# A change to a kernel

A Trainium2 kernel in Tile for eight cores. Each change is traced through the code before it is run; then its result is given, and at the end why.

## The inputs

From the reference program:

~~~python
D_MODEL = 1024
BATCH = 1
SEQ = 1024
DEPTH = 1
NSA_HEADS = 8
NSA_KV_GROUPS = 2
NSA_HEAD_DIM = 64
CMP_LEN = 32
CMP_STRIDE = 16
CMP_HIDDEN = 128
SLC_LEN = 64
N_SELECT = 16
WINDOW = 512
Q_BLOCK = 128
FORCE_SCORE = 1e4
HGRN_HEADS = 4
HGRN_KEY_DIM = 128
HGRN_VAL_DIM = 128
HGRN_CHUNK = 64
D_FF = -(-8 * D_MODEL // (3 * 256)) * 256
RMS_EPS = 1e-6
NSA_WIDTH = NSA_HEADS * NSA_HEAD_DIM
NSA_KV_WIDTH = NSA_KV_GROUPS * NSA_HEAD_DIM
HGRN_KEY_WIDTH = HGRN_HEADS * HGRN_KEY_DIM
HGRN_VAL_WIDTH = HGRN_HEADS * HGRN_VAL_DIM
MIX_WIDTH = NSA_WIDTH + HGRN_VAL_WIDTH
IN_SIZES = (NSA_WIDTH,) + (NSA_KV_WIDTH,) * 6 + (3 * NSA_HEADS, HGRN_KEY_WIDTH, HGRN_KEY_WIDTH, HGRN_VAL_WIDTH, HGRN_VAL_WIDTH)
IN_WIDTH = sum(IN_SIZES)
kernel_name = 'nsa_hgrn2_hybrid_layer'
_drawn_inputs = setup_float32
def setup_float32(seed: int = 0) -> dict:
    key = jax.random.key(0)
    k = jax.random.split(key, 17)
    f32 = jnp.float32
    dh = NSA_HEAD_DIM
    def nrm(kk, shape, scale):
        return jax.random.normal(kk, shape, f32) * scale
    return {
        'x': nrm(k[0], (BATCH, SEQ, D_MODEL), 1.0),
        'norm_mix': 1.0 + nrm(k[1], (DEPTH, D_MODEL), 0.02),
        'w_in': nrm(k[2], (DEPTH, D_MODEL, IN_WIDTH), D_MODEL ** -0.5),
        'q_norm': 1.0 + nrm(k[3], (DEPTH, dh), 0.02),
        'k_norm': 1.0 + nrm(k[4], (DEPTH, 3, dh), 0.02),
        'cmp_pos_k': nrm(k[5], (DEPTH, CMP_LEN, dh), 0.5),
        'cmp_pos_v': nrm(k[6], (DEPTH, CMP_LEN, dh), 0.5),
        'cmp_k_w1': nrm(k[7], (DEPTH, CMP_LEN * dh, CMP_HIDDEN), (CMP_LEN * dh) ** -0.5),
        'cmp_k_w2': nrm(k[8], (DEPTH, CMP_HIDDEN, dh), CMP_HIDDEN ** -0.5),
        'cmp_v_w1': nrm(k[9], (DEPTH, CMP_LEN * dh, CMP_HIDDEN), (CMP_LEN * dh) ** -0.5),
        'cmp_v_w2': nrm(k[10], (DEPTH, CMP_HIDDEN, dh), CMP_HIDDEN ** -0.5),
        'hgrn_lb_logits': nrm(k[11], (DEPTH + 1, HGRN_KEY_WIDTH), 0.5),
        'hgrn_o_norm': 1.0 + nrm(k[12], (DEPTH, HGRN_VAL_DIM), 0.02),
        'w_out': nrm(k[13], (DEPTH, MIX_WIDTH, D_MODEL), MIX_WIDTH ** -0.5),
        'norm_ffn': 1.0 + nrm(k[14], (DEPTH, D_MODEL), 0.02),
        'w_gate_up': nrm(k[15], (DEPTH, D_MODEL, 2 * D_FF), D_MODEL ** -0.5),
        'w_down': nrm(k[16], (DEPTH, D_FF, D_MODEL), D_FF ** -0.5),
    }
def setup_float32(seed=0):
    import zlib
    import numpy as np
    out = dict(_drawn_inputs(seed))
    spreads = {}
    factors = {'norm_mix': 4.07,
     'q_norm': 8.0,
     'k_norm': 8.0,
     'cmp_pos_k': 2.792,
     'hgrn_o_norm': 7.136,
     'norm_ffn': 13.1,
     'cmp_pos_v': 4.645}
    for name, (base, spread) in spreads.items():
        noise = np.random.default_rng([zlib.crc32(name.encode()), seed]).standard_normal(out[name].shape)
        drawn = base * np.exp(spread * noise) if base else spread * noise
        out[name] = jnp.asarray(drawn.astype(out[name].dtype))
    for name, factor in factors.items():
        out[name] = (out[name] * factor).astype(out[name].dtype)
    return out
def setup_inputs():
    return {k: jnp.asarray(v).astype(jnp.bfloat16) for k, v in setup_float32(0).items()}
~~~

## The kernel

This version passes the check below.

~~~python
import concourse.bass as bass
from concourse import mybir
bf = mybir.dt.bfloat16
f16 = mybir.dt.float16
f32 = mybir.dt.float32
u8 = mybir.dt.uint8
u16 = mybir.dt.uint16
ACT = mybir.ActivationFunctionType
ALU = mybir.AluOpType
AX = mybir.AxisListType
GROUPS = [list(range(8))]
NEG = -1.0e30
EPS = 1e-6
FMIN = 4.5e-5
def input_shard_spec():
    return {
        "x": (None, ("core_a", "core_b", "hbm"), None),
        "hgrn_lb_logits": (None, ("core_a", "core_b")),
        "hgrn_o_norm": (None, "hbm"),
    }
def after(tc, late, early, sync=True):
    cls = mybir.DependencyClass.Sync if sync else mybir.DependencyClass.NoSync
    tc.add_manual_dep(late.ins, early.ins.name, mybir.DependencyInfo(cls, mybir.DependencyReason.DATA), reason="order")
class Pinned:
    def __init__(self, tc, eng):
        self.tc, self.eng = tc, eng
    def __getattr__(self, name):
        f = getattr(self.eng, name)
        return lambda *a, **k: self.tc.keep_in_program_order(f(*a, **k))
def kernel(tc, ins, outs):
    nc = tc.nc
    V, S, G, T, SP = nc.vector, nc.scalar, nc.gpsimd, nc.tensor, nc.sync
    x = ins["x"][0]
    w_in = ins["w_in"][0].rearrange("(k p) n -> p k n", p=128)
    out = outs[0][0]
    wg_cm = tc.sbuf_pool(name="wgu", bufs=1)
    wpool = wg_cm.__enter__()
    pw_cm = tc.sbuf_pool(name="pwo", bufs=1, side="right")
    pw = pw_cm.__enter__()
    pc_cm = tc.sbuf_pool(name="pc", bufs=1)
    pc = pc_cm.__enter__()
    p0_cm = tc.sbuf_pool(name="p0", bufs=1)
    p0 = p0_cm.__enter__()
    p1_cm = tc.sbuf_pool(name="p1", bufs=1)
    p1 = p1_cm.__enter__()
    psA_cm = tc.psum_pool(name="psA", bufs=2)
    psA = psA_cm.__enter__()
    psW_cm = tc.psum_pool(name="psW", bufs=2)
    psW = psW_cm.__enter__()
    psB_cm = tc.psum_pool(name="psB", bufs=2)
    psB = psB_cm.__enter__()
    def pA(shape, dt=f32):
        return psA.tile(shape, dt, name="pa", tag="pa")
    def pB(shape, dt=f32):
        return psB.tile(shape, dt, name="pb", tag="pb")
    def pW(shape, dt=f32):
        return psW.tile(shape, dt, name="pw", tag="pw")
    wgu = wpool.tile([128, 7, 5632], bf, name="wgu")
    wo = pw.tile([128, 8, 1024], bf, name="wo")
    xs = pc.tile([128, 1024], bf, name="xs")
    SP.dma_start(out=xs[:], in_=x[:, :])
    prm = p1.tile([8, 128], bf, name="prm", offset=3072)
    S.dma_start(out=prm[:], in_=ins["norm_mix"][0].rearrange("(k p) -> k p", p=128))
    prm2 = p1.tile([37, 128], bf, name="prm2", offset=3328)
    V.memset(prm2[:], 1.0)
    wkvp = p1.tile([128, 8, 768], bf, name="wkvp", offset=8192)
    for q in range(2):
        SP.dma_start(out=wkvp[:, 4 * q:4 * q + 4, :], in_=w_in[:, 4 * q:4 * q + 4, 512:1280])
    pid = SP.partition_id()
    g4 = pid // 4
    h2 = pid // 2
    def colseg(dst, off, n):
        return SP.dma_start(out=dst, in_=w_in[:, :, bass.ds(off, n)])
    w5 = p1.tile([128, 8, 128], bf, name="w5", offset=0)
    w1t = p1.tile([128, 8, 64], bf, name="w1t", offset=2048)
    w4 = p1.tile([128, 8, 128], bf, name="w4", offset=6144)
    wkv = p1.tile([128, 32, 128], bf, name="wkv", offset=8192)
    wt = p1.tile([128, 8, 132], bf, name="wt", offset=42048)
    kvcT = p1.tile([128, 8, 128], f16, name="kvcT", offset=18432)
    colseg(w1t[:], pid * 64, 64)
    G.dma_start(out=prm2[0:32, 64:128], in_=ins["cmp_pos_k"][0])
    G.dma_start(out=prm2[0:32, 0:64], in_=ins["cmp_pos_v"][0])
    G.dma_start(out=prm2[32:34, :], in_=ins["hgrn_lb_logits"][:, :])
    G.dma_start(out=prm2[34:35, 0:64], in_=ins["q_norm"][:, :])
    G.dma_start(out=prm2[35:36, :].rearrange("o (a d) -> o a d", a=2), in_=ins["k_norm"][:, 1:3, :])
    G.dma_start(out=prm2[36:37, 0:64], in_=ins["k_norm"][0][0:1, :])
    on_b = p0.tile([128, 64], bf, name="on_b")
    nfb = pc.tile([128, 8], bf, name="nfb")
    wk2 = p0.tile([128, 64], bf, name="wk2")
    wv2 = p0.tile([128, 64], bf, name="wv2")
    def mid_loads(gate):
        for d in (
            colseg(w5[:], h2 * 128 + 1816, 128),
            colseg(w4[:], h2 * 128 + 1304, 128),
        ):
            after(tc, d, gate)
    def late_loads(gate):
        ds = [
            SP.dma_start(out=wkv[64:128], in_=ins["cmp_k_w1"][0].rearrange("(l p) h -> p l h", p=64)),
            SP.dma_start(out=wkv[0:64], in_=ins["cmp_v_w1"][0].rearrange("(l p) h -> p l h", p=64)),
            SP.dma_start(out=wk2[:], in_=ins["cmp_k_w2"][0]),
            SP.dma_start(out=wv2[:], in_=ins["cmp_v_w2"][0]),
            colseg(wt[:, :, 0:64], pid * 64 + 2328, 64),
            colseg(wt[:, :, 64:128], pid * 64 + 2840, 64),
            colseg(wt[:, :, 128:131], pid * 3 + 1280, 3),
            SP.dma_start(out=on_b[:], in_=ins["hgrn_o_norm"][:, :].partition_broadcast(128)),
            SP.dma_start(out=nfb[:], in_=ins["norm_ffn"][0].rearrange("(k p) -> p k", p=128)),
        ]
        wov = ins["w_out"][0]
        wgv = ins["w_gate_up"][0].rearrange("(k p) n -> p k n", p=128)
        for k in range(7):
            ds.append(SP.dma_start(out=wgu[:, k, :], in_=wgv[:, k, :]))
            if k == 5:
                ds.append(SP.dma_start(out=wo[:], in_=wov.rearrange("(k p) n -> p k n", p=128)))
        for q, d in enumerate(ds):
            after(tc, d, gate)
            if q:
                after(tc, d, ds[q - 1], False)
    idb = pc.tile([128, 128], bf, name="idb")
    G.memset(idb[:], 1.0)
    G.affine_select(out=idb[:], in_=idb[:], compare_op=ALU.is_equal, fill=0.0, base=0, pattern=[[-1, 128]], channel_multiplier=1)
    idh = p0.tile([128, 128], f16, name="idh")
    G.tensor_copy(idh[:], idb[:])
    epsc = pc.tile([128, 1], f32, name="epsc")
    V.memset(epsc[:], EPS)
    zt = p0.tile([128, 128], bf, name="zt")
    V.memset(zt[:], 0.0)
    def fill(n):
        ps = pW([128, 512])
        for _ in range(n):
            mm = T.matmul(ps[:], lhsT=zt[:], rhs=zt[:].unsqueeze(1).to_broadcast([128, 4, 128]), start=True, stop=True)
        return mm
    fill(9)
    S.preload_act_table_set("natural_log_exp_and_others")
    scr = p0.tile([128, 1024], bf, name="E", tag="E", bufs=5)
    ss = p0.tile([128, 1], f32, name="ss")
    S.activation(scr[:], xs[:], ACT.Square, accum_out=ss[:])
    rx1 = p0.tile([128, 1], f32, name="rx1")
    S.activation(ss[:], ss[:], ACT.Ln, scale=1.0 / 1024, bias=epsc[:])
    rstd = S.activation(rx1[:], ss[:], ACT.Exp, scale=-0.5)
    xh = p0.tile([128, 1024], f16, name="E", tag="E", bufs=5)
    V.tensor_scalar_mul(xh[:], xs[:], rx1[:])
    ptp = pB([128, 8], bf)
    T.transpose(ptp[:], prm[:], idb[0:8, 0:8])
    nmT = pc.tile([128, 8], f32, name="nmT")
    V.tensor_copy(nmT[:], ptp[:])
    xl_ = []
    xT = []
    for a in range(2):
        ptx = pB([128, 4, 128], f16)
        for k in range(4):
            T.transpose(ptx[:, k, :], xh[:, (4 * a + k) * 128:(4 * a + k + 1) * 128], idh[:])
        xl = p0.tile([128, 4, 128], f16, name="E", tag="E", bufs=5)
        V.tensor_tensor(xl[:], ptx[:], nmT[:, 4 * a:4 * a + 4].unsqueeze(2).to_broadcast([128, 4, 128]), ALU.mult)
        xl_.append(xl)
        xT.append(p1.tile([128, 8, 4, 128], f16, name=f"xT{a}", offset=21568 + 8192 * a))
    with tc.collective(replica_groups=GROUPS, shared_outs=[xT[0][:], xT[1][:]], sems=2) as cc:
        incs = []
        for a in range(2):
            incs.append(cc.remote_dma_broadcast_einops(xT[a][:].rearrange("p r k t -> p r (k t)"), xl_[a][:].rearrange("p k t -> p (k t)"), remote_sem=cc.sems[a], repeat="R p f -> S p R f"))
        for a in range(2):
            cc.wait_inc(cc.sems[a], incs[a], acquire=[xT[a][:]])
    mC = p0.tile([128, 128], bf, name="mC")
    V.memset(mC[:], 0.0)
    G.affine_select(out=mC[:], in_=mC[:], compare_op=ALU.is_ge, fill=NEG, base=0, pattern=[[-1, 128]], channel_multiplier=1)
    mE = p0.tile([128, 128], bf, name="mE")
    V.memset(mE[:], 0.0)
    G.affine_select(out=mE[:], in_=mE[:], compare_op=ALU.is_gt, fill=NEG, base=0, pattern=[[1, 128]], channel_multiplier=-1)
    mM = p0.tile([128, 8, 63], bf, name="mM")
    V.memset(mM[:], 0.0)
    G.affine_select(out=mM[:], in_=mM[:], compare_op=ALU.is_ge, fill=NEG, base=-31, pattern=[[128, 8], [-16, 63]], channel_multiplier=1)
    bd = p0.tile([128, 128], bf, name="bd")
    V.memset(bd[:], 0.0)
    V.memset(bd[0:64, 0:64], 1.0)
    V.memset(bd[64:128, 64:128], 1.0)
    mDf = p0.tile([128, 128], f32, name="E", tag="E", bufs=5)
    V.memset(mDf[:], 1.0)
    G.affine_select(out=mDf[:], in_=mDf[:], compare_op=ALU.is_ge, fill=0.0, base=0, pattern=[[1, 128]], channel_multiplier=-1)
    G.affine_select(out=mDf[:], in_=mDf[:], compare_op=ALU.is_ge, fill=0.0, base=0, pattern=[[-16, 8], [0, 16]], channel_multiplier=1)
    mD = p0.tile([128, 128], u8, name="mD")
    G.tensor_copy(mD[:], mDf[:])
    onec = p0.tile([128, 1], f32, name="onec")
    V.memset(onec[:], 1.0)
    qa = p0.tile([128, 1024], f16, name="qa")
    ksa = p0.tile([128, 1024], f16, name="ksa")
    kwa = p0.tile([128, 1024], f16, name="kwa")
    kca = p0.tile([128, 64], f16, name="kca")
    V.memset(qa[64:128, :], 0.0)
    for t, r, n in ((ksa, 0, 1024), (kwa, 1, 1024), (kca, 2, 64)):
        V.memset(t[64:128, :], 1.0)
        G.affine_select(out=t[64:128, :], in_=t[64:128, :], compare_op=ALU.is_equal, fill=0.0, base=-r, pattern=[[0, n]], channel_multiplier=1)
    VV = p0.tile([128, 8, 3, 65], bf, name="VV")
    V.memset(VV[:, :, :, 64:65], 1.0)
    vca = p0.tile([64, 65], bf, name="vca")
    V.memset(vca[:, 64:65], 1.0)
    pkv = pA([128, 1024])
    for k in range(8):
        for lo, hi in ((0, 512), (512, 768)):
            kvm = T.matmul(pkv[:, lo:hi], lhsT=xl_[k // 4][:, k % 4, :], rhs=wkvp[:, k, lo:hi], start=(k == 0), stop=(k == 7))
        if k == 4:
            kvmm = kvm
    kv = pkv[:, 0:768].rearrange("p (b g d) -> p b g d", b=6, g=2)
    ksw = kv[:, 2:6:2]
    sk = p0.tile([128, 2, 2, 64], f32, name="z", tag="z", bufs=3)
    S.activation(sk[:], ksw, ACT.Square)
    rk4 = p0.tile([128, 2, 2], f32, name="rk4")
    V.tensor_reduce(rk4[:], sk[:], axis=AX.X, op=ALU.add)
    S.activation(rk4[:], rk4[:], ACT.Ln, scale=1.0 / 64, bias=epsc[:])
    rstd = S.activation(rk4[:], rk4[:], ACT.Exp, scale=-0.5)
    kn = p1.tile([128, 2, 256], f16, name="kn", offset=20480)
    V.tensor_tensor(kn[:, :, 0:128].rearrange("p g (b d) -> p b g d", b=2), ksw, rk4[:].unsqueeze(3).to_broadcast([128, 2, 2, 64]), ALU.mult)
    S.activation(kn[:, :, 128:192], kv[:, 1], ACT.Copy)
    S.activation(kn[:, :, 192:256], kv[:, 0], ACT.Copy)
    ptp = pB([128, 37], bf)
    T.transpose(ptp[:], prm2[:], idb[0:37, 0:37])
    prT = p0.tile([128, 37], f32, name="prT")
    V.tensor_copy(prT[:], ptp[:])
    pos = p0.tile([128, 32], bf, name="pos")
    V.tensor_copy(pos[:], ptp[:, 0:32])
    V.tensor_scalar_mul(prT[0:64, 34:35], prT[0:64, 34:35], 0.125)
    gn1 = prT[0:64, 34:35]
    gn2 = prT[:, 35:36]
    gn0 = prT[0:64, 36:37]
    pk1 = p0.tile([128, 2, 4, 256], f16, name="z", tag="z", bufs=3)
    pk2 = p0.tile([128, 2, 4, 128], f16, name="E", tag="E", bufs=5)
    V.tensor_copy(pk1[:, :, 0, 128:192].bitcast(bf), kv[:, 3])
    V.tensor_copy(pk1[:, :, 0, 192:256].bitcast(bf), kv[:, 5])
    Tk = Pinned(tc, T)
    pf_ = pW([128, 512])
    for _ in range(8):
        Tk.matmul(pf_[:], lhsT=zt[:], rhs=zt[:].unsqueeze(1).to_broadcast([128, 4, 128]), start=True, stop=True)
    ptk = pB([128, 4, 128], f16)
    for g in range(2):
        for e in range(2):
            tr = Tk.transpose(ptk[:, g * 2 + e, :], kn[:, g, e * 128:(e + 1) * 128], idh[:])
    V.tensor_scalar_mul(pk1[:, :, 0, 0:128], ptk[:, 0:4:2, :], gn2)
    S.activation(pk2[:, :, 0, :], ptk[:, 1:4:2, :], ACT.Copy)
    for g in range(2):
        V.tensor_copy(pk1[:, g, 1:4, :], pk1[:, g, 0:1, :].to_broadcast([128, 3, 256]))
        V.tensor_copy(pk2[:, g, 1:4, :], pk2[:, g, 0:1, :].to_broadcast([128, 3, 128]))
    rk1 = p1.tile([128, 8, 256], f16, name="rk1", offset=37952)
    with tc.collective(replica_groups=GROUPS, shared_outs=[rk1[:], kvcT[:]], sems=2) as cc:
        i1 = cc.remote_dma_broadcast_einops(rk1[:].bitcast(u16), pk1[:].rearrange("p g q f -> p (g q) f").bitcast(u16), remote_sem=cc.sems[0], rearrange="R p S f -> S p R f")
        i2 = cc.remote_dma_broadcast_einops(kvcT[:], pk2[:].rearrange("p g q f -> p (g q) f"), remote_sem=cc.sems[1], rearrange="R p S f -> S p R f")
        cc.wait_inc(cc.sems[0], i1, acquire=[rk1[:]])
        cc.wait_inc(cc.sems[1], i2, acquire=[kvcT[:]])
    G.tensor_copy(ksa[0:64, :].rearrange("p (r t) -> p r t", r=8), rk1[0:64, :, 0:128])
    G.tensor_copy(kwa[0:64, :].rearrange("p (r t) -> p r t", r=8), rk1[64:128, :, 0:128])
    vcopy = G.tensor_copy(VV[:, :, 0:2, 0:64], rk1[:, :, 128:256].bitcast(bf).rearrange("p r (b d) -> p r b d", b=2))
    def xr(k, hh):
        return xT[k // 4][:, hh * 4:hh * 4 + 4, k % 4, :]
    mid_loads(kvmm)
    V, S, T, G = Pinned(tc, V), Pinned(tc, S), Pinned(tc, T), Pinned(tc, G)
    H0, H1 = slice(0, 512), slice(512, 1024)
    def proj_h(ps, w, hh):
        for k in range(8):
            T.matmul(ps[:, hh * 512:(hh + 1) * 512], lhsT=w[:, k, :], rhs=xr(k, hh), start=(k == 0), stop=(k == 7))
    lb = p0.tile([128, 1], f32, name="lb")
    oml = p0.tile([128, 1], f32, name="oml")
    nom = p0.tile([128, 1], f32, name="nom")
    fg = p0.tile([128, 1024], f32, name="fg")
    bx = p0.tile([128, 1025], f32, name="bx")
    b = bx[:, 1:1025]
    kk = p0.tile([128, 1024], bf, name="kk")
    qq = p0.tile([128, 1024], bf, name="qq")
    hq = p1.tile([128, 1024], f32, name="hq", offset=0)
    def ebuf():
        return p0.tile([128, 1024], bf, name="E", tag="E", bufs=5)
    def zbuf():
        return p0.tile([128, 1024], f32, name="z", tag="z", bufs=3)
    V.tensor_tensor(lb[:], prT[:, 33:34], prT[:, 32:33], ALU.subtract)
    V.tensor_scalar_min(lb[:], lb[:], 42.0)
    S.activation(lb[:], lb[:], ACT.Exp)
    V.tensor_scalar_add(lb[:], lb[:], 1.0)
    V.reciprocal(lb[:], lb[:])
    V.tensor_scalar_max(lb[:], lb[:], FMIN)
    V.tensor_scalar(oml[:], lb[:], -1.0, 1.0, op0=ALU.mult, op1=ALU.add)
    V.tensor_scalar_mul(nom[:], oml[:], -1.0)
    G.memset(bx[:, 0:1], 0.0)
    pq = pA([128, 1024])
    for k in range(8):
        for hh in range(2):
            mm = T.matmul(pq[:64, hh * 512:(hh + 1) * 512], lhsT=w1t[:, k, :], rhs=xr(k, hh), start=(k == 0), stop=(k == 7))
        if k == 4:
            late_loads(mm)
    sqt = ebuf()
    S.activation(sqt[:64], pq[:64], ACT.Square)
    tg = p0.tile([128, 1024], f16, name="tg", tag="tg", bufs=1)
    V.tensor_scalar_mul(tg[:64], pq[:64], gn1)
    pf = pA([128, 1024])
    proj_h(pf, w5, 0)
    lnt = zbuf()
    for hs in (H0, H1):
        pn = pB([128, 512])
        T.matmul(pn[:64], lhsT=bd[:64, :64], rhs=sqt[:64, hs], start=True, stop=True)
        S.activation(lnt[:64, hs], pn[:64], ACT.Ln, scale=1.0 / 64, bias=epsc[:64])
    V.tensor_scalar_max(fg[:, H0], pf[:, H0], -42.0)
    S.activation(fg[:, H0], fg[:, H0], ACT.Exp, scale=-1.0)
    rt = p0.tile([128, 1024], f16, name="E", tag="E", bufs=5)
    S.activation(rt[:64], lnt[:64], ACT.Exp, scale=-0.5)
    proj_h(pf, w5, 1)
    V.tensor_tensor(qa[0:64, :], tg[0:64, :], rt[0:64, :], ALU.mult)
    V.tensor_scalar_max(fg[:, H1], pf[:, H1], -42.0)
    l1 = zbuf()
    def logs(hs):
        S.activation(l1[:, hs], fg[:, hs], ACT.Ln, bias=1.0)
        S.activation(fg[:, hs], fg[:, hs], ACT.Ln, scale=lb[:], bias=1.0)
    def scan(hh):
        hs = slice(hh * 512, (hh + 1) * 512)
        V.tensor_tensor_scan(out=bx[:, 1 + hh * 512:513 + hh * 512], data0=fg[:, hs], data1=l1[:, hs], initial=bx[:, hh * 512:hh * 512 + 1], op0=ALU.add, op1=ALU.subtract)
    logs(H0)
    S.activation(fg[:, H1], fg[:, H1], ACT.Exp, scale=-1.0)
    scan(0)
    ph = pA([128, 1024])
    proj_h(ph, w4, 0)
    logs(H1)
    V.tensor_scalar_max(hq[:, H0], ph[:, H0], -42.0)
    S.activation(hq[:, H0], hq[:, H0], ACT.Exp, scale=-1.0)
    scan(1)
    sq = ebuf()
    S.activation(l1[:], l1[:], ACT.Exp, scale=-1.0)
    def zsub(view_b, ref, shape_pat, z=None, **kw):
        z = z or zbuf()
        G.tensor_tensor(z[:].rearrange(shape_pat, **kw), view_b, ref, ALU.subtract)
        return z
    b16 = b.rearrange("p (n c) -> p n c", c=16)
    b128 = b.rearrange("p (n c) -> p n c", c=128)
    s128 = bx[:, 0:1024].rearrange("p (n c) -> p n c", c=128)
    z16 = zsub(b16, b16[:, :, 7:8].to_broadcast([128, 64, 16]), "p (n c) -> p n c", c=16)
    z128 = zsub(b128, b128[:, :, 127:128].to_broadcast([128, 8, 128]), "p (n c) -> p n c", c=128)
    hb = p0.tile([128, 2], f32, name="hb")
    hx = p0.tile([128, 2, 63], f32, name="hx")
    phs = [pB([128, 64]), pB([128, 64])]
    rows = [slice(64, 128), slice(0, 64)]
    for l in range(32):
        for u in range(2):
            T.matmul(phs[u][:, 63:64], lhsT=wkv[rows[u], l, :], rhs=pos[rows[u], l:l + 1], start=(l == 0), stop=(l == 31))
    for l in range(32):
        for u in range(2):
            T.matmul(phs[u][:, 0:63], lhsT=wkv[rows[u], l, :], rhs=kvcT[rows[u]].rearrange("p r t -> p (r t)")[:, l:l + 993:16], start=(l == 0), stop=(l == 31))
    for u in range(2):
        V.tensor_copy(hb[:, u:u + 1], phs[u][:, 63:64])
        V.tensor_scalar_add(hx[:, u, :], phs[u][:, 0:63], hb[:, u:u + 1])
    h2t = p0.tile([128, 2, 63], f32, name="h2t")
    V.tensor_tensor(h2t[:], hx[:], hx[:], ALU.mult)
    V.tensor_scalar(h2t[:], h2t[:], 0.044715, 1.0, op0=ALU.mult, op1=ALU.add)
    V.tensor_tensor(h2t[:], h2t[:], hx[:], ALU.mult)
    V.tensor_scalar_max(h2t[:], h2t[:], -26.0)
    S.activation(h2t[:], h2t[:], ACT.Exp, scale=-1.5957691216057308)
    S.activation(h2t[:], h2t[:], ACT.Ln, bias=1.0)
    S.activation(h2t[:], h2t[:], ACT.Exp, scale=-1.0)
    e16p = ebuf()
    S.activation(e16p[:], z16[:], ACT.Exp)
    V.tensor_scalar(kk[:], l1[:], nom[:], oml[:], op0=ALU.mult, op1=ALU.add)
    sg = p0.tile([128, 8, 67], f32, name="sg")
    hg = p0.tile([128, 8, 67], f32, name="hg")
    sgg = p0.tile([128, 8, 64], bf, name="sgg")
    def values(c0):
        n = min(3, 8 - c0)
        pt = pB([128, 3, 131])
        for i in range(n):
            for k in range(8):
                T.matmul(pt[:, i, :], lhsT=xT[k // 4][:, c0 + i, k % 4, :], rhs=wt[:, k, 0:131], start=(k == 0), stop=(k == 7))
        return pt[:, 0:n, :], c0, n
    def values_out(pt, c0, n):
        S.activation(VV[:, c0:c0 + n, 2, 0:64], pt[:, :, 0:64], ACT.Copy)
        S.activation(hg[:, c0:c0 + n, :], pt[:, :, 64:131], ACT.Copy)
    maxm = p0.tile([128, 8, 3], f32, name="maxm")
    negm = p0.tile([128, 8, 3], f16, name="negm")
    def rm_sel(i):
        q = qa[:, i * 128:(i + 1) * 128]
        ps = pA([128, 1024]) if i >= 4 else pW([128, 512])
        nk = (i + 1) * 128
        for lo in range(0, nk, 512):
            hi = min(nk, lo + 512)
            T.matmul(ps[:, lo:hi], lhsT=q, rhs=ksa[:, lo:hi], start=True, stop=(hi != nk))
        T.matmul(ps[:, nk - 128:nk], lhsT=idb[:], rhs=mC[:], start=False, stop=True)
        V.tensor_reduce(maxm[:, i, 0:1], ps[:, 0:nk], axis=AX.X, op=ALU.max)
    def rm_win(i):
        q = qa[:, i * 128:(i + 1) * 128]
        nk = (i + 1) * 128
        ps = pA([128, 1024]) if i >= 4 else pW([128, 512])
        k0 = max(0, i - 4) * 128
        nw = nk - k0
        for lo in range(0, nw, 512):
            hi = min(nw, lo + 512)
            T.matmul(ps[:, lo:hi], lhsT=q, rhs=kwa[:, k0 + lo:k0 + hi], start=True, stop=False)
            if lo == 0 and i >= 4:
                T.matmul(ps[:, 0:128], lhsT=idb[:], rhs=mE[:], start=False, stop=(hi != nw))
            if hi == nw:
                T.matmul(ps[:, nw - 128:nw], lhsT=idb[:], rhs=mC[:], start=False, stop=True)
        V.tensor_reduce(maxm[:, i, 1:2], ps[:, 0:nw], axis=AX.X, op=ALU.max)
    def finish_max(g, *between):
        i = 4 * g
        pcm = pB([128, 4, 63])
        for ii in range(4):
            T.matmul(pcm[:, ii, :], lhsT=qa[:, (i + ii) * 128:(i + ii + 1) * 128], rhs=kca[:, 0:63], start=True, stop=False)
            T.matmul(pcm[:, ii, :], lhsT=idb[:], rhs=mM[:, i + ii, :], start=False, stop=True)
        ncm = p0.tile([128, 4], f32, name="ncm", tag="ncm", bufs=2)
        V.tensor_reduce(ncm[:], pcm[:], axis=AX.X, op=ALU.max)
        V.tensor_scalar_max(maxm[:, 4 * g:4 * g + 4, 2], ncm[:], -60000.0)
        V.tensor_scalar_mul(negm[:, 4 * g:4 * g + 4, :], maxm[:, 4 * g:4 * g + 4, :], -1.0)
        for f in between:
            f()
        pm = pB([128, 512])
        for i in range(4):
            T.matmul(pm[64:67, i * 128:(i + 1) * 128], lhsT=negm[:, 4 * g + i, :], rhs=idh[:], start=True, stop=True)
        V.tensor_copy(qa[64:67, g * 512:(g + 1) * 512], pm[64:67, :])
    def warm(n):
        ps = pW([128, 512])
        for _ in range(n):
            T.matmul(ps[:], lhsT=zt[:], rhs=zt[:].unsqueeze(1).to_broadcast([128, 4, 128]), start=True, stop=True)
    rm_sel(0)
    rm_win(0)
    proj_h(ph, w4, 1)
    V.tensor_scalar_max(hq[:, H1], ph[:, H1], -42.0)
    rm_sel(1)
    rm_win(1)
    v0 = values(0)
    S.activation(hq[:, H1], hq[:, H1], ACT.Exp, scale=-1.0)
    values_out(*v0)
    gl = p0.tile([128, 2, 63], f16, name="gl")
    V.tensor_tensor(gl[:], hx[:], h2t[:], ALU.mult)
    pk = pB([128, 2, 64])
    T.matmul(pk[:64, 0, 0:63], lhsT=wk2[:], rhs=gl[:, 0, :], start=True, stop=True)
    T.matmul(pk[:63, 1, :], lhsT=gl[:, 1, :], rhs=wv2[:], start=True, stop=True)
    ksq = p0.tile([64, 63], bf, name="ksq")
    S.activation(ksq[:], pk[:64, 0, 0:63], ACT.Square)
    kg = p0.tile([64, 63], f32, name="kg")
    V.tensor_scalar_mul(kg[:], pk[:64, 0, 0:63], gn0)
    V.tensor_copy(vca[0:63, 0:64], pk[:63, 1, :])
    rm_sel(2)
    rm_win(2)
    pn = pB([128, 64])
    T.matmul(pn[:64, 0:63], lhsT=bd[0:64, 0:64], rhs=ksq[:], start=True, stop=True)
    kl = p0.tile([64, 63], f32, name="kl")
    S.activation(hq[:], hq[:], ACT.Ln, bias=1.0)
    S.activation(kl[:], pn[:64, 0:63], ACT.Ln, scale=1.0 / 64, bias=epsc[:64])
    S.activation(kl[:], kl[:], ACT.Exp, scale=-0.5)
    v1 = values(3)
    S.activation(sq[:], hq[:], ACT.Exp, scale=-1.0)
    V.tensor_tensor(kca[0:64, 0:63], kg[:], kl[:], ALU.mult)
    rm_sel(3)
    rm_win(3)
    values_out(*v1)
    qh = p1.tile([128, 1024], bf, name="qh", offset=0)
    kh = p1.tile([128, 1024], bf, name="kh", offset=2048)
    ke = p1.tile([128, 1024], bf, name="ke", offset=4096)
    qc = p1.tile([128, 1024], bf, name="qc", offset=6144)
    e16m = ebuf()
    S.activation(e16m[:], z16[:], ACT.Exp, scale=-1.0)
    zq = zsub(b128, s128[:, :, 0:1].to_broadcast([128, 8, 128]), "p (n c) -> p n c", z=fg, c=128)
    ek = ebuf()
    S.activation(ek[:], z128[:], ACT.Exp, scale=-1.0)
    finish_max(0, lambda: V.tensor_tensor(qq[:], ph[:], sq[:], ALU.mult))
    eq = ebuf()
    S.activation(eq[:], zq[:], ACT.Exp)
    gd = p0.tile([128, 8], f32, name="gd")
    S.activation(gd[:].unsqueeze(2), zq[:].rearrange("p (n c) -> p n c", c=128)[:, :, 127:128], ACT.Exp)
    mixN = pc.tile([128, 8, 64], bf, name="mixN")
    mixH = pc.tile([128, 8, 66], bf, name="mixH")
    PTc = p0.tile([128, 1024], bf, name="tg", tag="tg", bufs=1)
    pt_off = [37952, 38976, 40000, 41024, 20480] + [21568 + 1024 * q for q in range(12)]
    off = {}
    seen = set()
    bins = [
        [[("s", 0)], [("s", 1), ("s", 3)], [("s", 2), ("w", 2)], [("w", 0)], [("w", 1), ("w", 3)]],
        [[("s", 0)], [("s", 1)], [("s", 2)], [("s", 3)], [("s", 4)], [("s", 5), ("s", 7)], [("s", 6), ("w", 1)],
         [("w", 0), ("w", 2)], [("w", 3)], [("w", 4)], [("w", 5), ("w", 7)], [("w", 6)]],
    ]
    def seg(g, br, j):
        lo = max(4 * g, j)
        hi = 4 * g + 4
        if br == "w":
            hi = min(hi, j + 5)
        return lo, hi
    def bin_scores(g, bi):
        ps = pW([128, 512])
        PT = p1.tile([128, 512], bf, name=f"PT{g}_{bi}", offset=pt_off[g * 5 + bi])
        pos = 0
        for br, j in bins[g][bi]:
            lo, hi = seg(g, br, j)
            n = (hi - lo) * 128
            ka = ksa if br == "s" else kwa
            dg = j >= 4 * g
            ed = br == "w" and hi == j + 5
            T.matmul(ps[:, pos:pos + n], lhsT=ka[:, j * 128:(j + 1) * 128], rhs=qa[:, lo * 128:hi * 128], start=True, stop=not (dg or ed))
            if dg:
                T.matmul(ps[:, pos:pos + 128], lhsT=mC[:], rhs=idb[:], start=False, stop=not ed)
            if ed:
                T.matmul(ps[:, pos + n - 128:pos + n], lhsT=mE[:], rhs=idb[:], start=False, stop=True)
            for i in range(lo, hi):
                off[(br, j, i)] = PT[:, pos + (i - lo) * 128:pos + (i - lo) * 128 + 128]
            pos += n
        S.activation(PT[:, 0:pos], ps[:, 0:pos], ACT.Exp)
    def bin_values(po, g, bi):
        for br, j in bins[g][bi]:
            lo, hi = seg(g, br, j)
            for i in range(lo, hi):
                first = i // 2 not in seen
                seen.add(i // 2)
                T.matmul(acc(po, g, i, 1 if br == "s" else 2), lhsT=off[(br, j, i)], rhs=VV[:, j, 0 if br == "s" else 1, :], start=first, stop=True, skip_group_check=True)
    def cmp_scores(g):
        pcc = pB([128, 512])
        T.matmul(pcc[:63, :], lhsT=kca[:, 0:63], rhs=qa[:, g * 512:(g + 1) * 512], start=True, stop=False)
        for i in range(4):
            T.matmul(pcc[:63, i * 128:(i + 1) * 128], lhsT=mM[:, 4 * g + i, :], rhs=idb[:], start=False, stop=(i == 3))
        S.activation(PTc[0:63, g * 512:(g + 1) * 512], pcc[:63, :], ACT.Exp)
    def cmp_values(po, g):
        for i in range(4 * g, 4 * g + 4):
            T.matmul(acc(po, g, i, 0), lhsT=PTc[0:63, i * 128:(i + 1) * 128], rhs=vca[0:63, :], start=False, stop=True, skip_group_check=True)
    def acc(po, g, i, br):
        o = (i - 4 * g) // 2 * 512 + (i % 2) * 195 + br * 65
        return po[:, o:o + 65]
    def pv_out(g, po):
        v = po[:].rearrange("p (h x) -> p h x", h=2)[:, :, 0:390].rearrange("p h (i b e) -> p h i b e", i=2, b=3)
        cf = p0.tile([128, 2, 2, 3], f32, name="cf", tag="cf", bufs=2)
        om = p0.tile([128, 2, 2, 3, 64], f32, name="om", tag="om", bufs=1)
        V.tensor_scalar_max(cf[:].unsqueeze(4), v[:, :, :, :, 64:65], 1e-30)
        V.reciprocal(cf[:], cf[:])
        V.tensor_tensor(cf[:], cf[:], sg[:, 4 * g:4 * g + 4, 64:67].rearrange("p (h i) b -> p h i b", h=2), ALU.mult)
        def half(h):
            V.tensor_tensor(om[:, h], v[:, h, :, :, 0:64], cf[:, h].unsqueeze(3).to_broadcast([128, 2, 3, 64]), ALU.mult)
            with nc.allow_low_precision(reason="sum of three branches, rounded once for the exchange"):
                V.tensor_reduce(mixN[:, 4 * g + 2 * h:4 * g + 2 * h + 2, :], om[:, h].rearrange("p i b e -> p i e b"), axis=AX.X, op=ALU.add)
        return half
    X, LB = {}, {}
    def level_exp(B):
        n = 512 // B
        bv = b.rearrange("p (n c) -> p n c", c=2 * B)
        z = zsub(bv, bv[:, :, B - 1:B].to_broadcast([128, n, 2 * B]), "p (n c) -> p n c", c=2 * B)
        e = ebuf()
        hv = lambda t: t[:].rearrange("p (n h c) -> p h n c", h=2, c=B)
        S.activation(hv(e)[:, 1], hv(z)[:, 1], ACT.Exp)
        S.activation(hv(e)[:, 0], hv(z)[:, 0], ACT.Exp, scale=-1.0)
        LB[B] = (e, hv)
    def level_mul(B):
        e, hv = LB[B]
        xl = p1.tile([128, 1024], bf, name=f"xl{B}", offset={64: 10240, 32: 12288, 16: 14336}[B])
        V.tensor_tensor(hv(xl)[:, 1], hv(e)[:, 1], hv(qq)[:, 1], ALU.mult)
        V.tensor_tensor(hv(xl)[:, 0], hv(e)[:, 0], hv(kk)[:, 0], ALU.mult)
        X[B] = xl
    rm_sel(4)
    bin_scores(0, 0)
    V.tensor_tensor(qh[:], qq[:], e16p[:], ALU.mult)
    rm_win(4)
    bin_scores(0, 1)
    rm_sel(5)
    level_exp(64)
    bin_scores(0, 2)
    rm_win(5)
    bin_scores(0, 3)
    V.tensor_tensor(kh[:], kk[:], e16m[:], ALU.mult)
    v2 = values(6)
    values_out(*v2)
    rm_sel(6)
    level_exp(32)
    bin_scores(0, 4)
    rm_win(6)
    cmp_scores(0)
    rm_sel(7)
    rm_win(7)
    level_exp(16)
    G.tensor_scalar_max(hg[:], hg[:], -42.0)
    def pv_first():
        warm(4)
        for bi in range(5):
            bin_values(po0, 0, bi)
        cmp_values(po0, 0)
    po0 = pA([128, 1024])
    finish_max(1, pv_first)
    warm(2)
    S.activation(sg[:], hg[:], ACT.Exp, scale=-1.0)
    S.activation(sg[:], sg[:], ACT.Ln, bias=1.0)
    S.activation(sg[:], sg[:], ACT.Exp, scale=-1.0)
    G.tensor_tensor(sgg[:], hg[:, :, 0:64], sg[:, :, 0:64], ALU.mult)
    G.tensor_tensor(sgg[:], sgg[:], on_b[:].unsqueeze(1).to_broadcast([128, 8, 64]), ALU.mult)
    V.tensor_tensor(ke[:], kk[:], ek[:], ALU.mult)
    bin_scores(1, 0)
    bin_scores(1, 1)
    level_mul(64)
    level_mul(32)
    pkt = pB([128, 8, 128], bf)
    for c in range(8):
        T.transpose(pkt[:, c, :], ke[:, c * 128:(c + 1) * 128], idb[:])
    ket = p1.tile([128, 8, 128], bf, name="ket", offset=8192)
    V.tensor_copy(ket[:], pkt[:])
    level_mul(16)
    V.tensor_tensor(qc[:], qq[:], eq[:], ALU.mult)
    bin_scores(1, 2)
    po1 = pA([128, 1024])
    bin_values(po1, 1, 0)
    bin_scores(1, 3)
    bin_values(po1, 1, 1)
    bin_scores(1, 4)
    pr = pB([128, 8, 64])
    for c in range(7):
        T.matmul(pr[:, c, :], lhsT=ket[:, c, :], rhs=VV[:, c, 2, 0:64], start=True, stop=True)
    st = p0.tile([128, 8, 64], f32, name="st")
    sb = p0.tile([128, 8, 64], bf, name="sb")
    V.tensor_copy(st[:, 1, :], pr[:, 0, :])
    for c in range(1, 7):
        V.scalar_tensor_tensor(st[:, c + 1, :], st[:, c, :], gd[:, c:c + 1], pr[:, c, :], op0=ALU.mult, op1=ALU.add)
    G.tensor_copy(sb[:, 1:8, :], st[:, 1:8, :])
    half = pv_out(0, po0)
    half(0)
    half(1)
    at = ebuf()
    def quad_levels(hh):
        pl = pB([128, 4, 128])
        T.matmul(pl[:], lhsT=zt[:], rhs=zt[:].unsqueeze(1).to_broadcast([128, 4, 128]), start=True, stop=False, skip_group_check=True)
        return pl
    def quad_chunk(pl, c):
        for B in (64, 32, 16):
            for s0 in range(0, 128, 2 * B):
                T.matmul(pl[s0:s0 + B, c % 4, s0 + B:s0 + 2 * B], lhsT=X[B][:, c * 128 + s0:c * 128 + s0 + B],
                         rhs=X[B][:, c * 128 + s0 + B:c * 128 + s0 + 2 * B], start=False, stop=True, skip_group_check=True)
    def quad_diag(hh, pl):
        ah = at[:].rearrange("p (c t) -> p c t", c=8)[:, 4 * hh:4 * hh + 4, :]
        S.activation(ah, pl[:], ACT.Copy)
        pd = pB([128, 4, 128])
        for c in range(4 * hh, 4 * hh + 4):
            T.matmul(pd[:, c % 4, :], lhsT=kh[:, c * 128:(c + 1) * 128], rhs=qh[:, c * 128:(c + 1) * 128], start=True, stop=True)
        V.copy_predicated(ah, mD[:].unsqueeze(1).to_broadcast([128, 4, 128]), pd[:])
    pl = quad_levels(0)
    quad_chunk(pl, 0)
    bin_values(po1, 1, 2)
    bin_scores(1, 5)
    quad_chunk(pl, 1)
    bin_values(po1, 1, 3)
    bin_scores(1, 6)
    quad_chunk(pl, 2)
    quad_chunk(pl, 3)
    quad_diag(0, pl)
    bin_values(po1, 1, 4)
    bin_scores(1, 7)
    pl = quad_levels(1)
    quad_chunk(pl, 4)
    quad_chunk(pl, 5)
    bin_values(po1, 1, 5)
    bin_scores(1, 8)
    quad_chunk(pl, 6)
    quad_chunk(pl, 7)
    quad_diag(1, pl)
    cmp_scores(1)
    bin_values(po1, 1, 6)
    bin_scores(1, 9)
    bin_values(po1, 1, 7)
    bin_scores(1, 10)
    bin_values(po1, 1, 8)
    bin_scores(1, 11)
    bin_values(po1, 1, 9)
    cmp_values(po1, 1)
    for bi in (10, 11):
        bin_values(po1, 1, bi)
    half = pv_out(1, po1)
    poh = pB([128, 8, 64])
    for c in range(8):
        T.matmul(poh[:, c, :], lhsT=at[:, c * 128:(c + 1) * 128], rhs=VV[:, c, 2, 0:64], start=True, stop=(c == 0))
        if c:
            T.matmul(poh[:, c, :], lhsT=qc[:, c * 128:(c + 1) * 128], rhs=sb[:, c, :], start=False, stop=True)
    osq = p0.tile([128, 8, 64], f32, name="z", tag="z", bufs=3)
    S.activation(osq[:], poh[:], ACT.Square)
    V.tensor_tensor(mixH[:, :, 0:64], poh[:], sgg[:], ALU.mult)
    half(0)
    V.tensor_reduce(mixH[:, :, 64:66].bitcast(f32), osq[:], axis=AX.X, op=ALU.add)
    half(1)
    warm(8)
    for src in (mixH[:, :, 0:64], mixN[:]):
        ps = pW([128, 512])
        for _ in range(6):
            T.matmul(ps[:], lhsT=zt[:], rhs=src, start=True, stop=True)
    V, S, G, T = nc.vector, nc.scalar, nc.gpsimd, nc.tensor
    rxN = pc.tile([128, 8, 64], bf, name="rxN")
    rxH = pc.tile([128, 8, 66], bf, name="rxH")
    with tc.collective(replica_groups=GROUPS, shared_outs=[rxH[:]], sems=1) as cc:
        inc = cc.remote_dma_broadcast_einops(rxH[:].bitcast(u16), mixH[:].bitcast(u16), remote_sem=cc.sems[0], rearrange="R p S f -> S p R f")
        cc.wait_inc(cc.sems[0], inc, acquire=[rxH[:]])
    with tc.collective(replica_groups=GROUPS, shared_outs=[rxN[:]], sems=1) as cc:
        inc = cc.remote_dma_broadcast_einops(rxN[:], mixN[:], remote_sem=cc.sems[0], rearrange="R p S f -> S p R f")
        cc.wait_inc(cc.sems[0], inc, acquire=[rxN[:]])
    V, S, T, G = Pinned(tc, V), Pinned(tc, S), Pinned(tc, T), Pinned(tc, G)
    px2 = [pW([128, 512]), pW([128, 512])]
    for hh in range(2):
        T.matmul(px2[hh][:, 0:512], lhsT=idb[:], rhs=xs[:, hh * 512:(hh + 1) * 512], start=True, stop=False)
    def mix_t(src):
        pt = pB([128, 4, 128], bf)
        for j in range(4):
            T.transpose(pt[:, j, :], src[:, j * 128:(j + 1) * 128], idb[:])
        mT = pc.tile([128, 4, 128], bf, name="mT", tag="mT", bufs=2)
        V.tensor_copy(mT[:], pt[:])
        return mT
    def out_proj(mT, k0, last):
        for hh in range(2):
            for j in range(4):
                T.matmul(px2[hh][:, 0:512], lhsT=mT[:, j, :], rhs=wo[:, k0 + j, hh * 512:(hh + 1) * 512], start=False, stop=(last and j == 3))
    s4 = pc.tile([128, 4], f32, name="s4")
    sv = rxH[:, :, 64:66].bitcast(f32).rearrange("p (h e) o -> p h (e o)", e=2)
    V.tensor_tensor(s4[:].unsqueeze(2), sv[:, :, 0:1], sv[:, :, 1:2], ALU.add)
    S.activation(s4[:], s4[:], ACT.Ln, scale=1.0 / 128, bias=epsc[:])
    r4 = pc.tile([128, 4], f32, name="r4")
    S.activation(r4[:], s4[:], ACT.Exp, scale=-0.5)
    mn = pc.tile([128, 8, 64], bf, name="mn")
    mnop = V.tensor_tensor(mn[:].rearrange("p (h e) f -> p h e f", e=2), rxH[:, :, 0:64].rearrange("p (h e) f -> p h e f", e=2),
                           r4[:].unsqueeze(2).unsqueeze(3).to_broadcast([128, 4, 2, 64]), ALU.mult)
    mTh = mix_t(mn[:].rearrange("p r f -> p (r f)"))
    mTn = mix_t(rxN[:].rearrange("p r f -> p (r f)"))
    out_proj(mTh, 4, False)
    out_proj(mTn, 0, True)
    p1_cm.__exit__(None, None, None)
    p0_cm.__exit__(None, None, None)
    p3_cm = tc.sbuf_pool(name="p3", bufs=1, reuse_waits="tile")
    p3 = p3_cm.__enter__()
    wg7 = p3.tile([128, 5632], bf, name="wg7")
    after(tc, SP.dma_start(out=wg7[:], in_=ins["w_gate_up"][0][896:1024, :]), mnop)
    x2b = p3.tile([128, 1024], bf, name="x2b")
    x2 = p3.tile([128, 1024], f32, name="x2")
    hT = p3.tile([128, 8, 128], bf, name="hT")
    sc2 = p3.tile([128, 1024], bf, name="sc2")
    ss2 = p3.tile([128, 2], f32, name="ss2")
    def h_t(hh):
        pt = pB([128, 4, 128], bf)
        for k in range(4):
            T.transpose(pt[:, k, :], x2b[:, hh * 512 + k * 128:hh * 512 + (k + 1) * 128], idb[:])
        V.tensor_tensor(hT[:, 4 * hh:4 * hh + 4, :], pt[:], nfb[:, 4 * hh:4 * hh + 4].unsqueeze(2).to_broadcast([128, 4, 128]), ALU.mult)
    V.tensor_copy(x2b[:, H0], px2[0][:, 0:512])
    S.activation(x2b[:, H1], px2[1][:, 0:512], ACT.Copy)
    h_t(0)
    h_t(1)
    for hh, hs in enumerate((H0, H1)):
        S.activation(sc2[:, hs], px2[hh][:, 0:512], ACT.Square, accum_out=ss2[:, hh:hh + 1])
    for hh, hs in enumerate((H0, H1)):
        V.tensor_copy(x2[:, hs], px2[hh][:, 0:512])
    V, S, G, T = nc.vector, nc.scalar, nc.gpsimd, nc.tensor
    sst = p3.tile([128, 1], f32, name="sst")
    V.tensor_tensor(sst[:], ss2[:, 0:1], ss2[:, 1:2], ALU.add)
    rs2 = p3.tile([128, 1], f32, name="rs2")
    S.activation(rs2[:], sst[:], ACT.Ln, scale=1.0 / 1024, bias=epsc[:])
    ex = S.activation(rs2[:], rs2[:], ACT.Exp, scale=-0.5)
    pre = S.preload_act_table(ACT.Silu)
    if pre is not None:
        after(tc, pre, ex, False)
    wd = p3.tile([128, 22, 1024], bf, name="wd")
    wdv = ins["w_down"][0].rearrange("(k p) n -> p k n", p=128)
    for q in range(0, 22, 4):
        after(tc, SP.dma_start(out=wd[:, q:min(22, q + 4), :], in_=wdv[:, q:min(22, q + 4), :]), mnop)
    aT = p3.tile([128, 22, 128], bf, name="aT")
    for c in range(6):
        n = 512 if c < 5 else 256
        ps = pA([128, 2, 512])
        for u in range(2):
            for k in range(8):
                T.matmul(ps[:, u, 0:n], lhsT=hT[:, k, :], rhs=(wgu[:, k, :] if k < 7 else wg7[:])[:, u * 2816 + c * 512:u * 2816 + c * 512 + n], start=(k == 0), stop=(k == 7))
        sl = p3.tile([128, 512], bf, name="sl", tag="sl", bufs=2)
        S.activation(sl[:, 0:n], ps[:, 0, 0:n], ACT.Silu, scale=rs2[:])
        ac = p3.tile([128, 512], bf, name="ac", tag="ac", bufs=2)
        V.scalar_tensor_tensor(ac[:, 0:n], ps[:, 1, 0:n], rs2[:], sl[:, 0:n], op0=ALU.mult, op1=ALU.mult)
        pt = pB([128, 4, 128], bf)
        for q in range(n // 128):
            T.transpose(pt[:, q, :], ac[:, q * 128:(q + 1) * 128], idb[:])
        V.tensor_copy(aT[:, c * 4:c * 4 + n // 128, :], pt[:, 0:n // 128, :])
    parts = ((0, 256), (256, 256), (512, 256), (768, 256))
    evs = [p3.tile([128, 8, w], bf, name=f"ev{q}") for q, (c0, w) in enumerate(parts)]
    with tc.collective(replica_groups=GROUPS, shared_outs=[ev[:] for ev in evs], sems=len(parts)) as cc:
        incs = []
        for q, (c0, w) in enumerate(parts):
            qs = slice(c0, c0 + w)
            pdn = pB([128, w])
            for k in range(22):
                T.matmul(pdn[:], lhsT=aT[:, k, :], rhs=wd[:, k, qs], start=(k == 0), stop=(k == 21))
            ob = p3.tile([128, w], bf, name=f"ob{q}")
            V.tensor_tensor(ob[:], pdn[:], x2[:, qs], ALU.add)
            incs.append(cc.remote_dma_broadcast_einops(evs[q][:], ob[:], remote_sem=cc.sems[q], repeat="R p f -> S p R f"))
        for q in range(len(parts)):
            cc.wait_inc(cc.sems[q], incs[q], acquire=[evs[q][:]])
    for q, (c0, w) in enumerate(parts):
        SP.dma_start(out=out[:, c0:c0 + w].rearrange("(r p) f -> p r f", p=128), in_=evs[q][:])
    p3_cm.__exit__(None, None, None)
    pw_cm.__exit__(None, None, None)
    psB_cm.__exit__(None, None, None)
    psW_cm.__exit__(None, None, None)
    psA_cm.__exit__(None, None, None)
    pc_cm.__exit__(None, None, None)
    wg_cm.__exit__(None, None, None)
~~~

## The check

Each version is built for the chip and then run in the instruction-level simulator with its race detector on. The run must end, and the outputs must be finite and agree with the reference within bounds. A version can fail by a data race, a semaphore race, a deadlock, NaN or inf, wrong values, a read of memory that it has not written, or a refusal by the build. The simulator fills memory that was never written with NaN and refuses most reads of bytes that still belong to an earlier tile. Tile gives a tile its slot at its first write; tiles of one tag take their slots in the order in which the code first writes them, while other ready work may be reordered; a deadlock over slots is found when the kernel is built.

## Change 1, to the kernel above

~~~diff
--- before.py
+++ after.py
@@ -276,7 +276,7 @@
     V.tensor_scalar_max(lb[:], lb[:], FMIN)
     V.tensor_scalar(oml[:], lb[:], -1.0, 1.0, op0=ALU.mult, op1=ALU.add)
     V.tensor_scalar_mul(nom[:], oml[:], -1.0)
-    G.memset(bx[:, 0:1], 0.0)
+    V.memset(bx[:, 0:1], 0.0)
     pq = pA([128, 1024])
     for k in range(8):
         for hh in range(2):
@@ -452,7 +452,8 @@
     zq = zsub(b128, s128[:, :, 0:1].to_broadcast([128, 8, 128]), "p (n c) -> p n c", z=fg, c=128)
     ek = ebuf()
     S.activation(ek[:], z128[:], ACT.Exp, scale=-1.0)
-    finish_max(0, lambda: V.tensor_tensor(qq[:], ph[:], sq[:], ALU.mult))
+    finish_max(0)
+    V.tensor_tensor(qq[:], ph[:], sq[:], ALU.mult)
     eq = ebuf()
     S.activation(eq[:], zq[:], ACT.Exp)
     gd = p0.tile([128, 8], f32, name="gd")
@@ -519,16 +520,22 @@
         V.tensor_scalar_max(cf[:].unsqueeze(4), v[:, :, :, :, 64:65], 1e-30)
         V.reciprocal(cf[:], cf[:])
         V.tensor_tensor(cf[:], cf[:], sg[:, 4 * g:4 * g + 4, 64:67].rearrange("p (h i) b -> p h i b", h=2), ALU.mult)
-        def half(h):
-            V.tensor_tensor(om[:, h], v[:, h, :, :, 0:64], cf[:, h].unsqueeze(3).to_broadcast([128, 2, 3, 64]), ALU.mult)
+        def half(h, part=None):
+            if part != 1:
+                V.tensor_tensor(om[:, h], v[:, h, :, :, 0:64], cf[:, h].unsqueeze(3).to_broadcast([128, 2, 3, 64]), ALU.mult)
+            if part == 0:
+                return
             with nc.allow_low_precision(reason="sum of three branches, rounded once for the exchange"):
                 V.tensor_reduce(mixN[:, 4 * g + 2 * h:4 * g + 2 * h + 2, :], om[:, h].rearrange("p i b e -> p i e b"), axis=AX.X, op=ALU.add)
         return half
-    X, LB = {}, {}
-    def level_exp(B):
+    X, LB, LZ = {}, {}, {}
+    def level_z(B):
         n = 512 // B
         bv = b.rearrange("p (n c) -> p n c", c=2 * B)
         z = zsub(bv, bv[:, :, B - 1:B].to_broadcast([128, n, 2 * B]), "p (n c) -> p n c", c=2 * B)
+        LZ[B] = z
+    def level_exp(B):
+        z = LZ[B]
         e = ebuf()
         hv = lambda t: t[:].rearrange("p (n h c) -> p h n c", h=2, c=B)
         S.activation(hv(e)[:, 1], hv(z)[:, 1], ACT.Exp)
@@ -542,17 +549,18 @@
         X[B] = xl
     rm_sel(4)
     bin_scores(0, 0)
-    V.tensor_tensor(qh[:], qq[:], e16p[:], ALU.mult)
     rm_win(4)
     bin_scores(0, 1)
     rm_sel(5)
+    level_z(64)
     level_exp(64)
+    level_z(32)
+    level_z(16)
+    G.tensor_tensor(qh[:], qq[:], e16p[:], ALU.mult)
+    G.tensor_tensor(kh[:], kk[:], e16m[:], ALU.mult)
     bin_scores(0, 2)
     rm_win(5)
     bin_scores(0, 3)
-    V.tensor_tensor(kh[:], kk[:], e16m[:], ALU.mult)
-    v2 = values(6)
-    values_out(*v2)
     rm_sel(6)
     level_exp(32)
     bin_scores(0, 4)
@@ -561,20 +569,15 @@
     rm_sel(7)
     rm_win(7)
     level_exp(16)
-    G.tensor_scalar_max(hg[:], hg[:], -42.0)
     def pv_first():
-        warm(4)
+        values_out(*values(6))
+        G.tensor_scalar_max(hg[:], hg[:], -42.0)
         for bi in range(5):
             bin_values(po0, 0, bi)
         cmp_values(po0, 0)
     po0 = pA([128, 1024])
     finish_max(1, pv_first)
     warm(2)
-    S.activation(sg[:], hg[:], ACT.Exp, scale=-1.0)
-    S.activation(sg[:], sg[:], ACT.Ln, bias=1.0)
-    S.activation(sg[:], sg[:], ACT.Exp, scale=-1.0)
-    G.tensor_tensor(sgg[:], hg[:, :, 0:64], sg[:, :, 0:64], ALU.mult)
-    G.tensor_tensor(sgg[:], sgg[:], on_b[:].unsqueeze(1).to_broadcast([128, 8, 64]), ALU.mult)
     V.tensor_tensor(ke[:], kk[:], ek[:], ALU.mult)
     bin_scores(1, 0)
     bin_scores(1, 1)
@@ -588,6 +591,11 @@
     level_mul(16)
     V.tensor_tensor(qc[:], qq[:], eq[:], ALU.mult)
     bin_scores(1, 2)
+    S.activation(sg[:], hg[:], ACT.Exp, scale=-1.0)
+    S.activation(sg[:], sg[:], ACT.Ln, bias=1.0)
+    S.activation(sg[:], sg[:], ACT.Exp, scale=-1.0)
+    G.tensor_tensor(sgg[:], hg[:, :, 0:64], sg[:, :, 0:64], ALU.mult)
+    G.tensor_tensor(sgg[:], sgg[:], on_b[:].unsqueeze(1).to_broadcast([128, 8, 64]), ALU.mult)
     po1 = pA([128, 1024])
     bin_values(po1, 1, 0)
     bin_scores(1, 3)
@@ -617,10 +625,10 @@
                          rhs=X[B][:, c * 128 + s0 + B:c * 128 + s0 + 2 * B], start=False, stop=True, skip_group_check=True)
     def quad_diag(hh, pl):
         ah = at[:].rearrange("p (c t) -> p c t", c=8)[:, 4 * hh:4 * hh + 4, :]
-        S.activation(ah, pl[:], ACT.Copy)
         pd = pB([128, 4, 128])
         for c in range(4 * hh, 4 * hh + 4):
             T.matmul(pd[:, c % 4, :], lhsT=kh[:, c * 128:(c + 1) * 128], rhs=qh[:, c * 128:(c + 1) * 128], start=True, stop=True)
+        S.activation(ah, pl[:], ACT.Copy)
         V.copy_predicated(ah, mD[:].unsqueeze(1).to_broadcast([128, 4, 128]), pd[:])
     pl = quad_levels(0)
     quad_chunk(pl, 0)
@@ -660,16 +668,18 @@
         if c:
             T.matmul(poh[:, c, :], lhsT=qc[:, c * 128:(c + 1) * 128], rhs=sb[:, c, :], start=False, stop=True)
     osq = p0.tile([128, 8, 64], f32, name="z", tag="z", bufs=3)
+    V.tensor_tensor(mixH[:, :, 0:64], poh[:], sgg[:], ALU.mult)
     S.activation(osq[:], poh[:], ACT.Square)
-    V.tensor_tensor(mixH[:, :, 0:64], poh[:], sgg[:], ALU.mult)
-    half(0)
+    half(0, 0)
     V.tensor_reduce(mixH[:, :, 64:66].bitcast(f32), osq[:], axis=AX.X, op=ALU.add)
+    half(0, 1)
     half(1)
     warm(8)
-    for src in (mixH[:, :, 0:64], mixN[:]):
-        ps = pW([128, 512])
-        for _ in range(6):
-            T.matmul(ps[:], lhsT=zt[:], rhs=src, start=True, stop=True)
+    px2 = [pW([128, 512]), pW([128, 512])]
+    for hh in range(2):
+        for src in (mixH[:, :, 0:64], mixH[:, :, 0:64], mixN[:]) + (() if hh else (mixN[:],)):
+            T.matmul(px2[hh][:, 0:512], lhsT=zt[:], rhs=src, start=True, stop=True)
+        T.matmul(px2[hh][:, 0:512], lhsT=idb[:], rhs=xs[:, hh * 512:(hh + 1) * 512], start=True, stop=False)
     V, S, G, T = nc.vector, nc.scalar, nc.gpsimd, nc.tensor
     rxN = pc.tile([128, 8, 64], bf, name="rxN")
     rxH = pc.tile([128, 8, 66], bf, name="rxH")
@@ -680,9 +690,6 @@
         inc = cc.remote_dma_broadcast_einops(rxN[:], mixN[:], remote_sem=cc.sems[0], rearrange="R p S f -> S p R f")
         cc.wait_inc(cc.sems[0], inc, acquire=[rxN[:]])
     V, S, T, G = Pinned(tc, V), Pinned(tc, S), Pinned(tc, T), Pinned(tc, G)
-    px2 = [pW([128, 512]), pW([128, 512])]
-    for hh in range(2):
-        T.matmul(px2[hh][:, 0:512], lhsT=idb[:], rhs=xs[:, hh * 512:(hh + 1) * 512], start=True, stop=False)
     def mix_t(src):
         pt = pB([128, 4, 128], bf)
         for j in range(4):
~~~

### Trace

1. The diff, in order.
 - `bx[:, 0:1]` is zeroed on V instead of G.
 - `qq` is computed after `finish_max(0)`, not between its halves; it reads `ph` (tag pa) and `sq` (tag E).
 - `half` gains `part`, splitting the multiply into `om` from the reduce into `mixN`.
 - `level_exp` is split; `level_z` writes tag z tiles for 64, 32 and 16 early.
 - `qh` and `kh` move from V to G, after the three `level_z`.
 - `values(6)` and the `hg` clamp move into `pv_first` and `warm(4)` goes (tags pb, pw).
 - The `sg`/`sgg` chain moves after `bin_scores(1, 2)`.
 - In `quad_diag` the copy of `pl` follows the `pd` matmuls.
 - The tail reorders `mixH`, `osq` and `half`; `px2` is allocated before the exchanges and takes the filler matmuls.

2. `bx`: `V.memset(bx[:, 0:1], 0.0)` comes before both scans, which run on V and read `bx[:, 0:1]` as `initial`. The column is written under the same name before `s128` reads it. This closes at once; Tile places the waits.

3. `qq`. Could V wait for T while T waits for V? In `finish_max(0)` V makes `negm`, T fills `pm`, V copies `qa[64:67]`, and then V does `qq`. The T work needed by the copy precedes `rm_sel(4)` in T order. Tag pa runs pkv, pq, pf, ph on slots 0, 1, 0, 1. `rm_sel(4)` takes pf's slot, whose last read was `fg[:, H1]`. `rm_win(4)` takes ph's slot and waits for `qq`, which needs only `ph`, `sq` and the earlier copy. No cycle forms.

4. Tag z has 3 buffers. First writes run sk 0, pk1 1, lnt 2, l1 0, z16 1, z128 2; `zq` uses `fg`. Then z64 takes slot 0, z32 slot 1, and the level-16 tile slot 2. Three level tiles are now live together. Who frees each slot?
 - Slot 0: l1 is last read by `V.tensor_scalar(kk[:], l1[:], ...)`, long before.
 - Slot 1: z16 is last read by the `e16m` exponential on S.
 - Slot 2: z128 is last read by the `ek` exponential on S.
 All three readers come earlier in program order and none depends on a later G instruction. `osq` is the next user and takes slot 0, freed by `level_exp(64)`. The count fits exactly.

5. Tag E has 5 buffers. The later tiles are sq 3, e16p 4, e16m 0, ek 1, eq 2, e64 3, e32 4, e16 0, at 1. With e64 written, five are live: e16p, e16m, ek, eq, e64. e64 itself needs sq freed, which `qq` does on V.
 e32 needs e16p freed by `G.tensor_tensor(qh[:], ...)`; e16 needs e16m freed by the G `kh`. Can G be blocked by S there? G's queue is z64, z32, z16, qh, kh. The subtractions wait for readers closed in step 4; `qh` waits for `qq` and `e16p`, `kh` for `kk` and `e16m`. `level_exp(32)` on S comes afterwards and is not needed by any of them. `at` needs ek freed by `ke`, on V before it. No cycle.

6. The moved products. `qq`, `kk`, `e16p` and `e16m` are in SBUF, so G may read them; the Trainium skill's PSUM page bars GpSimd from PSUM operands only. `qh` lies at p1 bytes 0-2048 and `kh` at 2048-4096, over `hq` at 0-4096. `hq` is last read by the `sq` exponential, earlier on S, so the G writes wait for a release that does arrive. Their readers are the `pd` matmuls far later. The GPSIMD page warns that cores do not wait for one another between Pool instructions, but these are per-partition operations and Tile adds its waits.

7. `values(6)` and tag pb (2 buffers). The order is pcc from `cmp_scores(0)`, pcm, pt, pm, pkt. pt needs pcc freed by the `PTc` exponential, which S runs before `level_exp(16)`; pm needs pcm freed by the `ncm` reduce; pkt needs pt freed by `values_out`. On S, `values_out` follows `level_exp(16)`, which waits only for `kh`. All resolve.
 Does `values(6)` still find `xT`? PT1_0 at 21568 lies over xT0 (21568-29760), and later bins reach 33856, inside xT1. The first, `bin_scores(1, 0)`, comes after `finish_max(1)`, so T has issued the `values(6)` reads first and the PT tile waits for the release.
 `VV[:, 6:8, 2]` is first read by `pr` at c = 6, later. `po0` reads only branches 0 and 1.

8. `hg` and `sg`. `values_out` writes chunks 6-7, the G clamp covers all eight, then S forms `sg`, and G forms `sgg`. Chunks 0-2 and 3-5 were written earlier. `pv_out(0, po0)` reads `sg[..., 64:67]` after `bin_scores(1, 4)`, so the write precedes it. G then does the `sb` copy, which waits for V's `st`; no `st` step needs `sgg`.

9. `quad_diag`. The pb order is pkt, pr, pl, pd, pl', pd'. pd takes pr's slot, freed by the `st` operations that V runs before; it does not need pl freed. pl' waits for the S copy, already queued on S before `bin_scores(1, 7)`. On `ah` the S copy still precedes the V predicated copy.

10. The tail. `half(0, 0)` writes `om[:, 0]`, `half(0, 1)` reduces it, and `half(1)` does both parts; `mixN` rows 4-7 are complete and rows 0-3 came from `pv_out(0, ...)`. `mixH[:, :, 64:66]` is written before the send. V and S both read `poh`; could they collide in its bank? Tile serialises two engines on one bank.

11. `px2`. The two pw slots hold `bin_scores(1, 11)`'s scores (freed by its exponential) and the `warm(8)` tile (no reader). px2[0] takes 4 fillers, px2[1] 3, each `start=True, stop=True`, with 512 columns in one bank. Does filler data remain? The next matmul, `lhsT=idb ... start=True, stop=False`, sets `first_mm`; the PSUM page says this clears that bank's bits and overwrites. T completes matmuls in order. `out_proj` then accumulates with `start=False`, and no later pw user exists. `mixH[:, :, 0:64]` and `mixN` are written before these reads, and semaphores and waits of the exchanges are untouched.

12. The riskiest new access is the early third z tile together with `qh`/`kh` on G freeing E slots for S. It is closed by the `ek` exponential preceding `level_z(16)` and by `qq` preceding both. No fault was found, so the forecast is that the version passes.

Verdict before the run: it passes the check (chance of passing: 88 in 100).

### Result

The version passed the check.

## Why change 1 passed

A near version deadlocked:

~~~text
concourse.bass_interp.DeadlockException: Deadlock detected!
Tile E_785 (needed by I-786, InstActivation from kernel.py::29) is waiting for a slot of tag 'E' (without tag= or offset=, a tile's tag is its name) of pool 'p0' (bufs=5); all of that tag's slots are held by E_569, E_695, E_698, E_720, E_757.
If the tiles on a line above must be live at the same time, raise bufs= for their tag or give some of them another tag.
Core 0, ins I-787, InstActivation from kernel.py::29 deadlocked waiting for instruction I-786, InstActivation from kernel.py::29 to start in instruction I-787
[cut]
~~~

From that version to this one:

~~~diff
--- before.py
+++ after.py
@@ -529,9 +529,12 @@
                 V.tensor_reduce(mixN[:, 4 * g + 2 * h:4 * g + 2 * h + 2, :], om[:, h].rearrange("p i b e -> p i e b"), axis=AX.X, op=ALU.add)
         return half
-    X, LB = {}, {}
-    def level_exp(B):
+    X, LB, LZ = {}, {}, {}
+    def level_z(B):
         n = 512 // B
         bv = b.rearrange("p (n c) -> p n c", c=2 * B)
         z = zsub(bv, bv[:, :, B - 1:B].to_broadcast([128, n, 2 * B]), "p (n c) -> p n c", c=2 * B)
+        LZ[B] = z
+    def level_exp(B):
+        z = LZ[B]
         e = ebuf()
         hv = lambda t: t[:].rearrange("p (n h c) -> p h n c", h=2, c=B)
@@ -550,5 +553,10 @@
     bin_scores(0, 1)
     rm_sel(5)
+    level_z(64)
     level_exp(64)
+    level_z(32)
+    level_z(16)
+    G.tensor_tensor(qh[:], qq[:], e16p[:], ALU.mult)
+    G.tensor_tensor(kh[:], kk[:], e16m[:], ALU.mult)
     bin_scores(0, 2)
     rm_win(5)
@@ -583,6 +591,4 @@
     level_mul(16)
     V.tensor_tensor(qc[:], qq[:], eq[:], ALU.mult)
-    V.tensor_tensor(qh[:], qq[:], e16p[:], ALU.mult)
-    V.tensor_tensor(kh[:], kk[:], e16m[:], ALU.mult)
     bin_scores(1, 2)
     S.activation(sg[:], hg[:], ACT.Exp, scale=-1.0)
~~~

The tightest place is tag `E`, `bufs=5`. When `level_exp(64)` has written its tile, `e16p`, `e16m`, `ek`, `eq` and that tile fill all five slots. The `level_exp(32)` tile needs the slot of `e16p`, whose only reader is the `qh` product. The `level_exp(16)` tile needs that of `e16m`, read only by `kh`.

In this version `G.tensor_tensor(qh[:], qq[:], e16p[:], ALU.mult)` and the `kh` line stand on Pool before `level_exp(32)`. They need `qq`, `kk`, the two exponentials and earlier Pool subtractions, none of which needs the new `E` tiles. The slots come free.

The near version ran the two products on V after `level_mul(16)`, and V is pinned. `level_mul(32)` reads the `level_exp(32)` tile, so V could not reach `qh` until S had written a tile that waits for `qh`. `ke` and `level_mul(64)`, which would free two other slots, stand earlier on V but behind the `qa[64:67]` copy of `finish_max(1)`; its `pm` matmuls wait on T behind `bin_values(po0, 0, 4)`, whose tile S writes after `level_exp(32)`. The message shows this: `E_785` waits with five holders. Likely `E_785` is the 32 tile, and `I-787` is its second exponential, held behind `I-786`. The message does not name the readers.

The rule, from the message and from Tile's slot handling: a slot is free only after its tile's readers, so where engines are pinned and all of a tag's slots are held, the readers of at least one holder must not stand behind users of the tile waiting for a slot.

The trace in hindsight. The forecast was right. Step 5 decided it: five live tiles, with the slots of `e16p` and `e16m` freed by `qh` and `kh` on G, which do not wait for the tiles that S writes next.

Three steps hold a false statement. Step 2 says that both scans read `bx[:, 0:1]` as `initial`; only the first does, and the second reads `bx[:, 512:513]`, which the first scan wrote on V, so nothing changes. Step 5 lists `sq` before `e16p`, but `sq` is first written after `e16p`, so slot numbers 3 and 4 do not follow for them; the count of five live tiles stands. Step 7 says `level_exp(16)` "waits only for `kh`"; its exponentials also read the tile that `level_z(16)` writes on G, so that write is awaited too. G issues it before `kh`, so no cycle follows.

Recounted and holding: z slots 0, 1, 2 for the three level tiles; PT offsets 21568 to 33856; 4 and 3 fillers in `px2`.

The result settles the slot doubts of steps 3 to 5, 7 and 9 for the build. The chip is not run.

To carry over. When multiplies that are a tile's last readers are moved relative to later users of the same tag on a pinned engine, list the live tiles against `bufs` and check that each freeing reader stands before any instruction that needs the waiting tile.
